# A change to a kernel

A Trainium2 kernel in raw Bass. Each change is traced through the code before it is run; then its result is given, and at the end why.

## The inputs

From the reference program:

~~~python
D_MODEL = 1024
BATCH = 1
SEQ = 512
DEPTH = 2
GRID_W = 64
CTX_LEN = 256
HEAD_DIM = 64
NA_HEADS = 8
NA_WIN_H = 8
NA_WIN_W = 16
GQA_Q_HEADS = 8
GQA_KV_HEADS = 2
GQA_REP = GQA_Q_HEADS // GQA_KV_HEADS
NA_WIDTH = NA_HEADS * HEAD_DIM
GQA_Q_WIDTH = GQA_Q_HEADS * HEAD_DIM
GQA_KV_WIDTH = GQA_KV_HEADS * HEAD_DIM
IN_SIZES = (NA_WIDTH, NA_WIDTH, NA_WIDTH, GQA_Q_WIDTH, GQA_KV_WIDTH, GQA_KV_WIDTH, D_MODEL, D_MODEL)
IN_COLS = sum(IN_SIZES)
IN_SPLITS = tuple(int(v) for v in np.cumsum(IN_SIZES)[:-1])
D_FF = -(-(8 * D_MODEL) // (3 * 256)) * 256
Q_BLOCK = 128
ROPE_THETA = 10000.0
EPS = 1e-6
SCALE = HEAD_DIM ** -0.5
DEPTH_2 = 1
CHUNK = 64
PLE_DIM = 256
D_MIX = D_MODEL
D_CONV = D_MIX // 2
D_LRU = D_MIX - D_CONV
CONV_HEADS = 8
LRU_HEADS = 8
LRU_HEAD_DIM = D_LRU // LRU_HEADS
CONV_WIDTH = 31
LRU_CONV_WIDTH = 4
LRU_C = 8.0
N_GROUPS = 4
EXPERTS_PER_GROUP = 8
N_EXPERTS = N_GROUPS * EXPERTS_PER_GROUP
TOP_K = 2
D_EXPERT = D_MODEL // 2
ROUTE_BLOCK = 128
def setup_inputs(seed=0):
    out = dict(first_inputs(seed))
    for name, value in second_inputs(seed + 1).items():
        if name != "x":
            out[name + "_2"] = value
    return out
def setup_inputs(seed=0):
    import zlib
    import numpy as np
    out = dict(_drawn_inputs(seed))
    spreads = {}
    factors = {'norm1': 4.526,
     'na_rpb': 4.149,
     'q_gain': 8.0,
     'k_gain': 8.0,
     'conv_dw_b_2': 2.967,
     'conv_ln_b_2': 3.854,
     'lru_b_r_2': 8.0,
     'lru_b_i_2': 13.361,
     'b_group_2': 4.986,
     'b_expert_2': 5.378,
     'g_ple_2': 7.754,
     'g_ple_proj_2': 2.884}
    for name, (base, spread) in spreads.items():
        noise = np.random.default_rng([zlib.crc32(name.encode()), seed]).standard_normal(out[name].shape)
        drawn = base * np.exp(spread * noise) if base else spread * noise
        out[name] = __import__('jax').numpy.asarray(drawn.astype(out[name].dtype))
    for name, factor in factors.items():
        out[name] = (out[name] * factor).astype(out[name].dtype)
    return out
~~~

## The kernel

This version passes the check below. Parts that the changes do not touch are left out, as marked.

~~~python
import concourse.bass as bass
from concourse import mybir
from contextlib import ExitStack
import numpy as np
P = 128
D = 1024
KD = D // P
NL, NC = 512, 256
T = NL + NC
LAYERS = 2
FF = 2816
KF = FF // P
# ... lines 13 to 16 left out
RING = 2
SLOT = KD * 256
KH = KF // 2
FFQ = (6, KH - 6)
# ... lines 21 to 26 left out
EVACUATION = {"mod_head": "-", "mod_rest": "-", "merge": "AAVVAAVV", "w_o": "V", "ffn_in0": "AV", "ffn_in1": "AV",
              "ffn_out0": "--VV", "ffn_out1": "--VV", "w_in2": "A", "w_out2": "V"}
DIRECT = ("mod_head", "mod_rest")
SLOT0 = {}
# ... lines 31 to 33 left out
for _l in range(LAYERS + 1):
    for _name, _count in layer_slots(_l) if _l < LAYERS else [("w_in2", 8), ("w_out2", 4)]:
        SLOT0[_l, _name] = len(CHUNKS)
# ... lines 37 to 54 left out
def splits(s):
    return sum(SPLIT[:s + 1])
# ... lines 57 to 80 left out
EVICTS = {"na": "AV", "ctx": "V", "gqa": "VAV"}
# ... lines 82 to 102 left out
def build(nc, stream, vecs, consts, xT, ctxT, bias, experts, router, router_b, lru_w, w_ple, pT, w_gate, out):
# ... lines 104 to 110 left out
    with es:
# ... lines 112 to 117 left out
        X = sb("X", [P, KD, T])
# ... lines 119 to 124 left out
        ring = at("ring", 0, RING * SLOT).rearrange("p (r n) -> p r n", n=SLOT)
        h_parts = at("h_parts", 4096, 2 * KD * T, f32r)
        B = at("first_block", B0, 26112)
        BR = at("half_slots", B0 + 22016, 4 * D, f32r)
# ... lines 129 to 142 left out
        tokens_up = at("tokens_up", 14336 + 24576, 3 * D, f32r)
# ... lines 144 to 158 left out
        fg = sb("final_and_mix_gain", [P, KD])
# ... lines 160 to 162 left out
        def view(t, at, *shape):
            n = int(np.prod(shape))
            ap = t[:, at:at + n]
            return ap.rearrange("p (a b) -> p a b", b=shape[-1]) if len(shape) == 2 else ap
        HS = [view(h_parts, i * KD * T, KD, T) for i in range(2)]
        SR = [view(BR, i * 2 * D, 2, D) for i in range(2)]
        KU = view(BR, 256, 5, T)
        KL = [view(kn_low, 0, 4, T)[:, t, :] for t in range(4)] + [kg_low[:, :]]
        KNA, Y = view(B, 0, 4, T), view(B, 3072, 8, T)
        QNA, QG = view(B, 3072, 4, T), view(B, 6144, 4, T)
        KG = view(B, 9216, 1, T)
        V = view(B, 9984, 6, 640)
        RAWH, SQH, NGH, CGH = (view(B, 13824 + i * 1536, 2, T) for i in range(4))
        PBN, PTN = view(B, 13824, 3, 512), view(B, 15360, 2, 1024)
        VS, BIAS = view(B, 17408, 3, 512), view(B, 19200, 4, 768)
        PTG, PBG = view(B, 13824, 2, 2 * T), view(B, 19200, 3, T)
# ... lines 179 to 181 left out
        RAW, SQ, CG = view(B, 0, 2, T), view(B, 1536, 2, T), view(B, 3072, 2, T)
        NG = SQ
        TM = view(B, 4608, 4, T)
# ... lines 185 to 192 left out
        H2 = [view(h2_parts, i * KD * NL, KD, NL) for i in range(2)]
        MIX = [view(mix_up, 0, KD, NL), view(mix_low, 0, KD, NL)]
        ps = [es.enter_context(nc.psum_tensor(f"ps{i}", [P, 1024], fp32)) for i in range(4)]
# ... lines 196 to 206 left out
        loaded = [sem(f"slot{r}_loaded") for r in range(RING)]
        steps = sem("steps_done")
# ... lines 209 to 221 left out
        hi_done = sem("upper_parts_ready")
        lo_done = sem("both_parts_ready")
# ... lines 224 to 276 left out
        WP = view(scr, 5120, 2, D)
# ... lines 278 to 286 left out
        def token_part(x, c, q):
            if x == 0 and c < 3:
                return tokens_up[:, c * D + q * 4 * P:c * D + (q + 1) * 4 * P].rearrange("p (a b) -> p a b", a=2)
# ... lines 290 to 293 left out
            at = (c - 2) * D + q * 4 * P
# ... lines 295 to 335 left out
            return (PBN if ALL_PAIRS[u // 2][1][0] else PBG)[:, u % 3, :]
        def p_turned(g):
            return (PTN if ALL_PAIRS[g][1][0] else PTG)[:, g % 2, :]
        def score_cols(g):
            pair = ALL_PAIRS[g][1]
            at = 512 * (g % 2) if kind(pair) != "gqa" else 0
            return slice(at, at + width(pair))
        def scores_free(g):
            near = [kind(ALL_PAIRS[x][1]) for x in (g, g - 1) if x >= 0]
            return 2 * g if "gqa" in near else 2 * g - 2
        def bias_rows(h, qb):
            at = 19200 + 768 * (h % 4) + 256 * (0, 1, 1, 2)[qb]
            return B[:, 18944:2 * at - 18944].rearrange("p (two n) -> p two n", two=2)[:, :, 0:256]
        def in_grid(ap):
            return ap.rearrange("p (r b c) -> p b r c", r=8, b=8)
        def in_blocks(ap):
            return ap.rearrange("p (b r c) -> p b r c", b=8, r=8)
        def updating_step(n, m):
            if n % 2:
                return 2 * SLOT0[n // 2, "w_o"] + m
            return 2 * SLOT0[n // 2 - 1, "ffn_out1"] + 4 * (m // 2) + 2 + m % 2
        def raw_half(s):
# ... lines 358 to 365 stand in the diff
            if isinstance(i, int):
                return evacuated(who, s + per * i)
            return (evacuated(who, s + per) - evacuated(who, s)) * i + evacuated(who, s)
        @block.sync
        def _(sp):
            def load(n, i=0):
                m = n - RING
                if m >= 0 and SPLIT[2 * m]:
                    sp.wait_ge(lo_done, 8 * i + splits(2 * m + 1))
                elif m >= 0:
                    sp.wait_ge(steps, 8 * i + (2 * m + 2))
                k = CHUNKS[n]
                sp.dma_start(ring[:, n % RING, 0:k * 256],
                             stream[ds(4 * i + n, 1), :, 0:k * 256].rearrange("a p n -> p (a n)"))\
                  .then_inc(loaded[n % RING], 16)
            def load_phase(n0, count):
                for n in range(n0, n0 + min(count, 4)):
                    load(n)
                rounds = count // 4 - 1
                if rounds > 0:
                    with sp.Fori(1, 1 + rounds) as i:
# ... lines 387 to 390 left out
            def load_at(n, i):
                m = n + 4 - RING
                if SPLIT[2 * m]:
                    sp.wait_ge(lo_done, 8 * i + (splits(2 * m + 1) - 8))
                else:
                    sp.wait_ge(steps, 8 * i + (2 * m - 6))
                k = CHUNKS[n]
                sp.dma_start(ring[:, n % RING, 0:k * 256],
                             stream[ds(4 * i + n, 1), :, 0:k * 256].rearrange("a p n -> p (a n)"))\
                  .then_inc(loaded[n % RING], 16)
# ... lines 401 to 403 left out
            load_phase(SLOT0[2, "w_in2"], 8)
            load_phase(SLOT0[2, "w_out2"], 4)
            sp.wait_ge(steps, 2 * N_STREAM)
# ... lines 407 to 420 left out
            for k in range(KD):
                sp.wait_ge(x_upd, 9 + k)
                sp.dma_start(out[k * P:(k + 1) * P, :], X[:, k, 0:NL]).then_inc(xo, 16)
            sp.wait_ge(xo, 16 * KD)
        @block.tensor
        def _(pe):
            def wait_slot(n, extra=0):
                pe.wait_ge(loaded[n % RING], 16 * (n // RING + 1) + extra)
            def wait_half(s, extra=0):
                u = previous_user(s)
                if u:
                    pe.wait_ge(evac[u[0]], u[1] + extra)
            def half_free(s, per=0, i=0):
                if isinstance(i, int):
                    wait_half(s + per * i)
                else:
                    who, count = previous_user(s + per)
                    inc = evacuated(who, s + per) - evacuated(who, s)
                    pe.wait_ge(evac[who], inc * i + (count - inc))
            def product(s, parts, nt, per=0, i=0, tile=0, start=True, stop=True, ready=None):
                pe.wait_ge(lo_done, per * i + splits(s))
                last_k = CHUNKS[s // 2] - 1
                for k in range(last_k + 1):
                    if ready:
                        ready(k)
                    for a, b in pieces(nt):
                        for n, (x, y) in enumerate(((0, 0), (0, 1), (1, 0))):
# ... lines 448 to 459 stand in the diff
            kept = []
            def mod_turn():
                tile, l = kept[-1]
                pe.wait_ge(mod_kept, len(kept))
                for half in range(2):
                    c = 768 + 96 * l + 2 * (tile + half)
                    last = nc.tensor.matmul(ps[3][:, c:c + 2], mrow[:, half * P:(half + 1) * P], fold, start=True, stop=True)
                last.then_inc(mod_turned, 1)
            def mod_slot(n, tile, l, first=False):
                if not first:
                    mod_turn()
                wait_slot(n)
                w = ring[:, n % RING, :].rearrange("p (k n) -> p k n", n=256)
                for k in range(KD):
                    g = 32 * (k % 4)
                    last = nc.tensor.matmul(ps[3][g:g + 32, 512:768], sc2[:, k, :], w[:, k, :], start=k < 4, stop=k >= 4)
                last.then_inc(steps, 2)
                kept.append((tile, l))
            def spread_sum(n, nt):
                pe.wait_ge(summed, 7 * n + 7)
                pe.wait_ge(squared, 8 * n + 8)
# ... lines 481 to 494 left out
            for l in range(LAYERS):
# ... lines 496 to 531 left out
                for j in range(18):
                    s = s0 + j
                    wait_half(s)
                    product(s, HS, ntq if j < 4 or 10 <= j < 14 else T, ready=h_tile(2 * l) if j == 0 else None)
# ... lines 536 to 545 left out
                NP = len(pairs)
# ... lines 547 to 625 left out
                for i in range(NP + 2):
                    ready = range(len(EVICTS[kind(pairs[i - 1])])) if 1 <= i <= NP else []
                    wide = i < NP and kind(pairs[i]) == "gqa"
                    if wide:
                        turn(i - 1, ready[:1])
                    if i < NP:
                        scores(i)
                    if not wide:
                        turn(i - 1, ready[:1])
# ... lines 635 to 640 left out
                    turn(i - 1, ready[1:])
# ... lines 642 to 644 left out
                def merge_round(i):
                    for j in range(4):
                        for half in range(2):
                            s = s0 + 2 * j + half
                            half_free(s, 8, i)
                            if j % 2 == 0:
                                product(s, HS, nt, 8, i)
                            else:
                                tile = 0 if j == 1 else 4
                                first = isinstance(i, int) and half == 0
                                product(s, YS2, nt, 8, i, tile,
                                        ready=(lambda k: pe.wait_ge(y_lo, 16 * l + tile + k + 1)) if first else None)
# ... lines 657 to 660 left out
                for j in range(8):
                    wait_half(s0 + j)
                    product(s0 + j, MS2, nt, ready=(lambda k: pe.wait_ge(y_lo, 16 * l + 9 + k)) if j == 0 else None)
                spread_sum(2 * l + 1, nt)
                for hf in range(2):
                    s0 = 2 * SLOT0[l, f"ffn_in{hf}"]
                    def ffn_in_slots(j0, j1, i=0):
                        for j in range(2 * j0, 2 * j1):
                            half_free(s0 + j, 4, i)
                            product(s0 + j, HS, nt, 4, i, ready=h_tile(2 * l + 1) if hf == 0 and j == 0 else None)
# ... lines 671 to 675 left out
                    def ffn_out_round(i):
                        for j in range(4):
# ... lines 678 to 680 left out
                            product(s0 + j, GS, nt, 4, i, FFQ[0] * (j // 2), start=j < 2, stop=j >= 2,
                                    ready=(lambda k: pe.wait_ge(gs_lo, done + FFQ[0] * (j // 2) + k + 1)) if first else None)
# ... lines 683 to 697 left out
            def first_tiles(k):
# ... lines 699 to 701 left out
            def before_last(k):
# ... lines 703 to 715 left out
            def convolve(n):
                t = PE_CONV[n]
                pe.wait_ge(scaled, SCALED["u", t])
                for d in range(TAPS):
                    c = n * TAPS + d
                    pe.wait_ge(diag, c + 1)
                    nc.tensor.matmul(ps[n][:, NL:2 * NL], DG[c], UC[:, t, d:d + NL], start=d == 0,
                                     stop=d == TAPS - 1).then_inc(conv_p, 1)
            def conv_mean():
                pe.wait_ge(gact, 8)
                pe.wait_ge(conv_k, 3)
                pe.wait_ge(conv_kp, 1)
                for t in range(4):
                    last = nc.tensor.matmul(ps[2][:, 0:NL], onesm, CV[:, t, :], start=t == 0, stop=t == 3)
                last.then_inc(lnm, 1)
            def conv_variance():
                for t in range(4):
                    pe.wait_ge(lns, t + 1)
                    last = nc.tensor.matmul(ps[3][:, 0:NL], onesm, TH[:, t, :], start=t == 0, stop=t == 3)
                last.then_inc(lnm, 1)
            s0 = 2 * SLOT0[2, "w_in2"]
# ... lines 737 to 746 stand in the diff
                    conv_mean()
                if j == 12:
                    conv_variance()
            s0 = 2 * SLOT0[2, "w_out2"]
            for j in range(8):
                s = s0 + j
                wait_half(s)
                product(s, MIX, NL, ready=(lambda k: pe.wait_ge((mix_loc, mix_lo)[k // 4], k % 4 + 1)) if j == 0 else None)
            spread_sum(4, NL)
            pe.wait_ge(r_in, 32)
            pe.wait_ge(h2, 8)
            for c in range(4):
                for k in range(KD):
                    last = nc.tensor.matmul(ps[3][:, c * 64:c * 64 + NR], H[:, k, c * P:(c + 1) * P], WR[:, k, :],
                                            start=k == 0, stop=k == KD - 1)
            last.then_inc(rl, 1)
            for c in range(3):
                if c < 2:
                    wait_half(2 * N_STREAM + c)
                for k in range(KD):
                    last = nc.tensor.transpose(ps[c][:, k * P:(k + 1) * P], H[:, k, c * P:(c + 1) * P], ident)
# ... lines 768 to 807 left out
            with pe.Fori(0, total) as i:
# ... lines 809 to 831 left out
                for kk in range(2):
                    q = 8 + 2 * kk
                    pe.wait_ge(m_load[q // 2], 32 * i + 32)
                    for k in range(2):
                        for n in range(2):
                            for x in range(2):
                                w = MR[:, q + x, k * D + 512 * n:k * D + 512 * n + 512]
# ... lines 839 to 886 left out
        def _(act):
            act.dma_start(vec[:, :], vecs).then_inc(inputs, 16)
            act.dma_start(cst[:, :], consts).then_inc(inputs, 16)
            for k in range(KD):
                act.dma_start(X[:, k, 0:NL], xT[k * P:(k + 1) * P, :]).then_inc(x_loaded, 16)
                act.dma_start(X[:, k, NL:T], ctxT[k * P:(k + 1) * P, :]).then_inc(x_loaded, 16)
# ... lines 893 to 896 left out
            def keep_mod(n):
                act.wait_ge(steps, 2 * n + 2)
                act.activation(mrow[:, :], ps[3][:, 512:768], ACT.Copy).then_inc(mod_kept, 1)
            def squares(n, nt, tiles=range(KD)):
                for m in tiles:
# ... lines 902 to 911 left out
                    act.activation(CGS[n][:, m % 2, 0:nt], X[:, m, 0:nt], ACT.Square).then_inc(squared, 1)
# ... lines 913 to 915 left out
            def upper_h(l, which, nt):
                n = 2 * l + which
                for k in range(KD):
# ... lines 919 to 925 left out
                    if k % 2:
                        last.then_inc(h_sum, 1)
                        act.wait_ge(h_sum, 4 * n + k // 2 + 1)
                        last = act.activation(HS[0][:, k, 0:nt], TM[:, k % 4, 0:nt], ACT.Copy)
                    last.then_inc(h_hi, 1)
            def upper(s, per=0, i=0):
                if not is_split(s):
                    return
                act.wait_ge(loaded[(s // 2) % RING], 4 * per * i + 16 * (s // 4 + 1))
                act.wait_ge(steps, per * i + (s - 1))
                act.activation(part(0, s), raw_half(s), ACT.Copy).then_inc(hi_done, 1)
            def gained(m):
                act.wait_ge(evac["V"], evacuated("V", updating_step(4, m)))
                act.wait_ge(small_q, LAYERS + 1)
                act.activation(H2[0][:, m, :], X[:, m, 0:NL], ACT.Copy, scale=fg[:, m:m + 1]).then_inc(y2_hi, 1)
                if m >= 2:
                    act.wait_ge(both_sums, 2 * m - 2)
                act.activation(SQP[:, m % 2, :], X[:, m, 0:NL], ACT.Square).then_inc(both_sq, 1)
                act.activation(SQP[:, 2 + m % 2, :], X[:, m, 0:NL], ACT.Square, scale=vcol("final_norm", m))\
# ... lines 945 to 947 left out
            for l in range(LAYERS):
                ntq = T if l == 0 else NL
                if l == 0:
                    upper(2 * SLOT0[0, "gq"])
                    upper(2 * SLOT0[0, "gq"] + 1)
                root(2 * l, T)
                upper_h(l, 0, T)
                def step_done(s):
                    upper(s + 2)
                    act.wait_ge(steps, s + 1)
                def keep_head(t):
# ... lines 959 to 964 left out
                    act.activation(RAWH[:, t % 2, 0:nt], ps[s % 2][:, 0:nt], ACT.Copy).then_inc(evac["A"], 1)
# ... lines 966 to 972 left out
                def keep_v_features(j, s):
# ... lines 974 to 980 left out
                    act.activation(RAWH[:, (j + 1) % 2, 0:T], ps[s % 2][:, 0:T], ACT.Copy).then_inc(evac["A"], 1)
                def keep_v(j):
# ... lines 983 to 985 left out
                    last = act.activation(V[:, :, at:at + P], ps[2][:, 0:T].rearrange("p (c n) -> p c n", n=P), ACT.Copy)
                    if j:
                        last = act.activation(VS[:, :, at:at + P], ps[3][:, 0:3 * P].rearrange("p (c n) -> p c n", n=P),
                                              ACT.Copy)
# ... lines 990 to 997 left out
                for j in range(4):
                    step_done(s + j)
                    act.activation(KNA[:, j, :], ps[(s + j) % 2][:, 0:T], ACT.Copy).then_inc(evac["A"], 1)
# ... lines 1001 to 1003 left out
                for j in range(4):
                    step_done(s + j)
                    act.activation(QNA[:, j, 0:ntq], ps[(s + j) % 2][:, 0:ntq], ACT.Copy, scale=QSCALE)\
# ... lines 1007 to 1014 left out
                NP = len(pairs)
                g0 = G0[l]
                slot = SLOT0[l, "mod_rest"]
                def upper_k(t):
                    src = KNA[:, t, :] if t < 4 else KG[:, 0, :]
                    act.activation(KU[:, t, :], src, ACT.Copy).then_inc(k_hi, 1)
                def keep_turned(i, groups):
                    for n in groups:
                        j = GROUP0[g0 + i] + n
                        if GROUP_BY[j] == "A":
                            act.wait_ge(s_tr, j + 1)
                            act.activation(p_turned(g0 + i)[:, 512 * n:512 * n + 512],
                                           ps[2][:, 512 * (j % 2):512 * (j % 2) + 512], ACT.Copy).then_inc(s_pt["A"], 1)
                def soften(i, half):
# ... lines 1029 to 1035 left out
                    act.activation(p_rows(u)[:, 0:width(pairs[i])], ps[half][:, score_cols(g)], ACT.Exp,
                                   bias=small[:, 0, u % 8:u % 8 + 1], scale=-1.0 if kind(pairs[i]) == "na" else 1.0,
                                   accum_out=small[:, 1, u % 8:u % 8 + 1]).then_inc(s_exp, 1)
                act.wait_ge(g_q, 5 * (l + 1))
                act.wait_ge(steps, 2 * SLOT0[l, "mod_rest"])
                upper_k(0)
                for i in range(NP + 2):
                    ready = range(len(EVICTS[kind(pairs[i - 1])])) if 1 <= i <= NP else []
                    wide = i < NP and kind(pairs[i]) == "gqa"
                    if not wide:
                        keep_turned(i - 1, ready[:1])
# ... lines 1047 to 1049 left out
                    keep_turned(i - 1, ready if wide else ready[1:])
                    if i >= 2:
# ... lines 1052 to 1055 left out
                        act.activation(yn[:, :, :], ps[3][:, 2 * P * (g % 2):2 * P * (g % 2) + 2 * P], ACT.Copy)\
# ... lines 1057 to 1064 left out
                upper(s0)
                upper(s0 + 1)
                act.wait_ge(s_y, g0 + NP)
                for k in range(KD):
                    act.activation(YS2[0][:, k, 0:nt], Y[:, k, 0:nt], ACT.Copy).then_inc(y_hi, 1)
                def gates(i):
                    for j in range(4):
                        for half in range(2):
                            s = s0 + 2 * j + half
                            upper(s + 2, 8, i)
                            if j % 2:
                                continue
                            act.wait_ge(steps, 8 * i + (s + 1))
# ... lines 1078 to 1085 left out
                act.wait_ge(steps, 2 * SLOT0[l, "w_o"])
                for k in range(KD):
                    act.wait_ge(merged, 8 * l + k + 1)
                    act.activation(MS2[0][:, k, 0:nt], M[:, k, 0:nt], ACT.Copy).then_inc(y_hi, 1)
                for m in range(KD):
                    upper(2 * SLOT0[l, "w_o"] + m + 2)
# ... lines 1092 to 1094 left out
                for hf in range(2):
                    s0 = 2 * SLOT0[l, f"ffn_in{hf}"]
                    done = (2 * l + hf) * KH
                    def hidden(j0, j1, i=0):
                        for j in range(j0, j1):
                            s = s0 + 2 * j
                            upper(s + 2, 4, i)
                            act.wait_ge(steps, 4 * i + (s + 1))
                            if j >= 2:
                                act.wait_ge(gs_lo, 2 * i + (done + j - 1))
                            act.activation(RAW[:, j % 2, 0:nt], ps[0][:, 0:nt], ACT.Silu).then_inc(evac["A"], 1)
                            upper(s + 3, 4, i)
                            act.wait_ge(evac["V"], ev("V", s + 1, 4, i))
                            if isinstance(i, int):
                                dst, src = GS[0][:, j, 0:nt], RAW[:, j % 2, 0:nt]
                            else:
                                dst, src = GS[0][:, ds(2 * i + j, 1), 0:nt], RAW[:, j % 2:j % 2 + 1, 0:nt]
                            act.activation(dst, src, ACT.Copy).then_inc(gs_hi, 1)
                    hidden(0, 3)
                    with act.Fori(0, (KH - 3) // 2) as i:
                        hidden(3, 5, i)
                    s0 = 2 * SLOT0[l, f"ffn_out{hf}"]
                    if hf == 0:
                        for j in range(16):
                            upper(s0 + j + 2)
                    else:
                        for j in range(16):
                            upper(s0 + j + 2)
                            if j % 4 >= 2 and l == 0:
                                squares(2, T, [2 * (j // 4) + j % 2])
                            elif j % 4 >= 2:
                                gained(2 * (j // 4) + j % 2)
# ... lines 1127 to 1146 stand in the diff
                    act.wait_ge(scaled, SCALED[{"g": "u", "v": "u", "x": "x", "l": "l"}[kind], t])
                act.activation(RW[:, i % 4, :], ps[s % 2][:, 0:NL], ACT.Copy).then_inc(evac["A"], 1)
            def conv_gate(i):
                act.wait_ge(scaled, SCALED[MIX_HALVES[i]])
                act.activation(RW[:, i % 4, :], RW[:, i % 4, :], ACT.Sigmoid).then_inc(sig_ok, 1)
            def lru_gelu(t):
                act.wait_ge(scaled, SCALED["l", t])
                act.activation(in_grid(GL[:, t, :]), in_blocks(RW[:, (12 + t) % 4, :]), ACT.Gelu_apprx_tanh).then_inc(gl_ok, 1)
            def diagonal(c):
                t, d = PE_CONV[c // TAPS], c % TAPS
                act.activation(DG[c], ident, ACT.Copy, scale=vcol("conv_w", 4 * d + t)).then_inc(diag, 1)
            def first_taps(t):
                act.wait_ge(scaled, SCALED["u", t])
                act.activation(CV[:, t, :], UC[:, t, 0:NL], ACT.Identity, scale=vcol("conv_w", t), bias=vcol("conv_b", t))\
                   .then_inc(tap_a, 1)
                if t == 2:
                    act.wait_ge(conv_k, 1)
                act.activation(CVB[t % 2], UC[:, t, 1:1 + NL], ACT.Copy, scale=vcol("conv_w", 4 + t)).then_inc(tap_a, 1)
            def first_short_taps():
                for t in range(4):
                    act.wait_ge(scaled, SCALED["x", t])
                    act.activation(XR[:, t, :], XL[:, t, 0:NL], ACT.Identity, scale=vcol("lru_w", t), bias=vcol("lru_b", t))\
# ... lines 1169 to 1176 left out
            act.activation(RS, ps[2][:, 0:NL], ACT.Copy).then_inc(rs_kept, 1)
            act.activation(RS1, ps[2][:, NL:2 * NL], ACT.Copy).then_inc(rs_kept, 1)
# ... lines 1179 to 1202 left out
            for t in range(4):
                act.wait_ge(gact, 2 * t + 1)
                act.activation(TH[:, t, :], LA[:, t, :], ACT.Tanh, scale=lam8[:, 6, t:t + 1]).then_inc(lth, 1)
            for t in range(4):
                act.wait_ge(lth, t + 1)
                act.activation(LA[:, t, :], LA[:, t, :], ACT.Exp, scale=lam8[:, 7, t:t + 1]).then_inc(lexp, 1)
# ... lines 1209 to 1220 left out
            act.activation(LNR, ps[3][:, 0:NL], ACT.Sqrt, bias=epsc[:, 0:1], scale=2.0).then_inc(lnr, 1)
            raw(13)
            for t in range(4):
                act.wait_ge(lnn, t + 1)
                act.activation(CV[:, t, :], CV[:, t, :], ACT.Silu, scale=vcol("ln_g", t), bias=vcol("ln_b", t))\
                   .then_inc(yconv, 1)
                act.wait_ge(yconv, t + 1)
                act.activation(in_blocks(MIX[0][:, t, :]), in_grid(CV[:, t, :]), ACT.Copy).then_inc(mix_hi, 1)
            def lru_upper(t):
                act.wait_ge(ylru, t + 1)
                act.activation(in_blocks(MIX[0][:, 4 + t, :]), in_grid(LH[:, t, :]), ACT.Copy).then_inc(mix_hi, 1)
# ... lines 1232 to 1241 left out
            for m in range(KD):
                upper(2 * SLOT0[2, "w_out2"] + m + 2)
                squares(4, NL, [m])
            root(4, NL)
            for c in range(4):
# ... lines 1247 to 1251 left out
                for q in range(2):
                    act.activation(token_part(0, c, q), ps[c % 3][:, 512 * q:512 * q + 512].rearrange("p (a b) -> p a b", a=2),
                                   ACT.Copy).then_inc(htk_a, 1)
            act.wait_ge(r_ok, 1)
            total = act.value_load(total_i[0:1, 0:1], min_val=PAIRS, max_val=PAIRS * (NL // CAP))
            def gathered(half, n):
                act.wait_ge(m_xg, 2 * n + (half - 1))
                act.activation(XT[:, half, :], ps[0][:, 512 * half:512 * half + 512], ACT.Copy).then_inc(m_xt, 1)
            def keep_tokens(n):
                act.wait_ge(m_tt, 2 * n)
                act.activation(scr[:, 512:1024], ps[0][:, 512:1024], ACT.Copy).then_inc(m_xga, 1)
            def slot_weights(n):
                act.wait_ge(m_selt, n)
                act.activation(SELT, ps[3][:, 0:512], ACT.Copy, accum_out=wslot[:, 0:1]).then_inc(m_w, 1)
# ... lines 1266 to 1269 left out
            with act.Fori(0, total) as i:
# ... lines 1271 to 1274 left out
                act.activation(scr[:, 3072:3584], ps[3][:, 512:1024], ACT.Copy).then_inc(m_gk, 1)
                act.wait_ge(m_w, i + 1)
                act.wait_ge(m_steps, 12 * i + 12)
                act.activation(YP[0], ps[2][:, :].rearrange("p (a b) -> p a b", a=2), ACT.Copy, scale=wslot[:, 0:1])\
# ... lines 1279 to 1285 left out
            for m in range(KD):
                squares(5, NL, [m])
                act.wait_ge(e_pe, m + 1)
                act.activation(EB[:, m, :], ps[m % 2][:, 0:NL], ACT.Copy).then_inc(e_k, 1)
# ... lines 1290 to 1303 left out
        def _(pool):
# ... lines 1305 to 1316 left out
            def lower(s, per=0, i=0):
                if not is_split(s):
                    return
                pool.wait_ge(hi_done, per * i + splits(s))
                nc.gpsimd.tensor_tensor(part(1, s), raw_half(s), part(0, s).bitcast(fp32), ALU.subtract)\
                    .then_inc(lo_done, 1)
            def lower_h(n, nt):
                for k in range(1, KD, 2):
                    pool.wait_ge(h_hi, 8 * n + k + 1)
                    nc.gpsimd.tensor_tensor(HS[1][:, k, 0:nt], TM[:, k % 4, 0:nt], HS[0][:, k, 0:nt].bitcast(fp32),
                                            ALU.subtract).then_inc(h_lop, 1)
# ... lines 1328 to 1341 left out
            for l in range(LAYERS):
# ... lines 1343 to 1348 left out
                for j in range(18):
# ... lines 1350 to 1352 left out
                    if j == 8:
                        pool.wait_ge(g_q, 5 * (l + 1))
                        nc.gpsimd.memset(B[:, 18944:19200], 0.0).then_inc(no_bias, 1)
# ... lines 1356 to 1358 left out
                NP = len(pairs)
                g0 = G0[l]
                def query_parts(i):
# ... lines 1362 to 1368 left out
                    nc.gpsimd.tensor_tensor(q_parts[:, 2 + g % 2, :], src, q_parts[:, g % 2, :].bitcast(fp32),
                                            ALU.subtract).then_inc(q_lo, 1)
# ... lines 1371 to 1373 left out
                pool.wait_ge(steps, 2 * SLOT0[l, "mod_rest"])
# ... lines 1375 to 1405 left out
                    s0 = 2 * SLOT0[l, f"ffn_out{hf}"]
                    if hf == 0:
                        for j in range(16):
                            lower(s0 + j + 2)
                    else:
                        for j in range(16):
                            if j < 14:
                                lower(s0 + j + 2)
                            if j % 4 >= 2 and l == 0:
                                sum_squares(2, T, [2 * (j // 4) + j % 2])
                            if j >= 14:
                                lower(s0 + j + 2)
            s0 = 2 * SLOT0[2, "w_in2"]
            pool.wait_ge(steps, s0)
            nc.gpsimd.memset(WB, 0.0).then_inc(wb_zero, 1)
            pool.wait_ge(wb_zero, 1)
            for j in range(2):
                lower(s0 + j + 2)
            for j in range(8):
                lo = (j % 2) * HD
                for g in range(2):
# ... lines 1427 to 1432 stand in the diff
                sum_squares(4, NL, [m])
                lower(2 * SLOT0[2, "w_out2"] + m + 2)
            for n in (5, 6):
                sum_squares(n, NL)
        @block.vector
        def _(dve):
            def rstd(n, nt):
                dve.wait_ge(rooted, n + 1)
                nc.vector.reciprocal(rms[:, 0:nt // P], rms[:, 0:nt // P]).then_inc(rstd_ok, 1)
                dve.wait_ge(rstd_ok, 2 * n + 1)
                c = nt // P
                nc.vector.tensor_tensor(NGS[n][:, 1, 0:nt].rearrange("p (c n) -> p c n", n=P),
                                        ident[:, None, :].to_broadcast([P, c, P]),
                                        rms[:, 0:c, None].to_broadcast([P, c, P]), ALU.mult).then_inc(rstd_ok, 1)
                dve.wait_ge(spread, n + 1)
            def times_rstd(n, nt):
                l, which = n // 2, n % 2
                rstd(n, nt)
                dve.wait_ge(mod_ready, n + 1)
                def kinds():
                    return [(kind, a, b) for kind, (a, b) in enumerate(((0, NL), (NL, nt))) if a < b]
                def lower_h(k):
                    dve.wait_ge(h_hi, 8 * n + k + 1)
                    for kind, a, b in kinds():
                        last = nc.vector.scalar_tensor_tensor(out=HS[1][:, k, a:b], in0=TM[:, k % 4, a:b],
                                                              scalar=mod[:, 48 * l + 24 * which + k, kind:kind + 1],
                                                              in1=HS[0][:, k, a:b].bitcast(fp32), op0=ALU.add,
                                                              op1=ALU.subtract)
                    last.then_inc(h_lov, 1)
                for k in range(KD):
                    if k >= 4:
                        dve.wait_ge((h_lov, h_lop)[k % 2], 4 * n + (k - 4) // 2 + 1)
                    for kind, a, b in kinds():
                        last = nc.vector.scalar_tensor_tensor(out=TM[:, k % 4, a:b], in0=X[:, k, a:b],
# ... lines 1467 to 1488 left out
            def mod_gain(l, which):
                for kind in range(2):
                    a = 48 * l + 24 * which + 8
                    ins = nc.vector.scalar_tensor_tensor(out=amod[:, 2 * l + which, :, kind], in0=mod[:, a:a + 8, kind],
                                                         scalar=1.0, in1=vcol(f"norm{which + 1}{l}", 0, 8),
                                                         op0=ALU.add, op1=ALU.mult)
                    ins.then_inc(mod_ready, 1) if kind else None
            dve.wait_ge(inputs, 32)
            nc.vector.tensor_tensor(fg[:, :], vcol("final_norm", 0, KD), vcol("g_mix", 0, KD), ALU.mult).then_inc(small_q, 1)
            for l in range(LAYERS):
                nc.vector.tensor_scalar(qg8[:, l:l + 1], vcol(f"q_gain{l}"), QSCALE, None, ALU.mult).then_inc(small_q, 1)
            for n in range(8):
                dve.wait_ge(steps, 2 * n + 2)
# ... lines 1502 to 1505 left out
            for l in range(LAYERS):
# ... lines 1507 to 1535 left out
                NP = len(pairs)
                g0 = G0[l]
                def lower_k(t):
                    dve.wait_ge(k_hi, 5 * l + t + 1)
                    nc.vector.tensor_tensor(KL[t], KNA[:, t, :] if t < 4 else KG[:, 0, :], KU[:, t, :].bitcast(fp32),
                                            ALU.subtract).then_inc(k_lo, 1)
# ... lines 1542 to 1548 left out
                def largest(i, half):
# ... lines 1550 to 1556 left out
                    if kind(pairs[i]) == "na":
# ... lines 1558 to 1561 left out
                        nc.vector.tensor_tensor_reduce(out=xs, in0=xs, in1=bias_rows(h, qb), scale=-1.0, scalar=3e38,
                                                       op0=ALU.add, op1=ALU.min, accum_out=top).then_inc(s_mx, 1)
                    else:
                        nc.vector.tensor_reduce(top, x, AX.X, ALU.max, negate=True).then_inc(s_mx, 1)
                lower_k(0)
                for i in range(NP + 2):
                    ready = range(len(EVICTS[kind(pairs[i - 1])])) if 1 <= i <= NP else []
                    wide = i < NP and kind(pairs[i]) == "gqa"
                    if wide:
                        keep_turned(i - 1, ready[:1])
# ... lines 1572 to 1574 left out
                    keep_turned(i - 1, ready[1:] if wide else ready)
# ... lines 1576 to 1590 left out
                def lower_y(parts, src, first):
                    for k in range(KD):
                        dve.wait_ge(y_hi, first + k + 1)
                        nc.vector.tensor_tensor(parts[1][:, k, 0:nt], src[:, k, 0:nt], parts[0][:, k, 0:nt].bitcast(fp32),
                                                ALU.subtract).then_inc(y_lo, 1)
                lower_y(YS2, Y, 16 * l)
                def products(i):
                    for j in (1, 3):
                        for half in range(2):
                            s = s0 + 2 * j + half
                            dve.wait_ge(steps, 8 * i + (s + 1))
# ... lines 1602 to 1616 left out
                def update(s, g0, m):
                    dve.wait_ge(steps, s + 1)
                    for kind, (a, b) in enumerate(((0, NL), (NL, nt))):
# ... lines 1620 to 1622 left out
                        last = nc.vector.scalar_tensor_tensor(out=X[:, m, a:b], in0=ps[s % 2][:, a:b], scalar=gate,
                                                              in1=X[:, m, a:b], op0=ALU.mult, op1=ALU.add)
# ... lines 1625 to 1628 left out
                for hf in range(2):
                    s0 = 2 * SLOT0[l, f"ffn_in{hf}"]
                    done = (2 * l + hf) * KH
                    def hidden(j0, j1, i=0):
                        for j in range(j0, j1):
                            s = s0 + 2 * j + 1
                            dve.wait_ge(steps, 4 * i + (s + 1))
# ... lines 1636 to 1644 left out
                            nc.vector.tensor_tensor(dst, g, hi.bitcast(fp32), ALU.subtract).then_inc(gs_lo, 1)
# ... lines 1646 to 1649 left out
                    for j in range(4):
                        for half in range(2):
                            update(s0 + 4 * j + 2 + half, 40, 2 * j + half)
                            if l == 1 and hf == 1:
                                m = 2 * j + half
                                dve.wait_ge(y2_hi, m + 1)
                                nc.vector.scalar_tensor_tensor(out=H2[1][:, m, :], in0=X[:, m, 0:NL], scalar=fg[:, m:m + 1],
                                                               in1=H2[0][:, m, :].bitcast(fp32), op0=ALU.mult,
                                                               op1=ALU.subtract).then_inc(y2_lo, 1)
# ... lines 1659 to 1663 left out
            def link(ins):
                links[0] += 1
                ins.then_inc(chain, 1)
                dve.wait_ge(chain, links[0])
            def plain_norm(n, name):
                rstd(n, NL)
                for k in range(KD):
                    nc.vector.scalar_tensor_tensor(out=H[:, k, 0:NL], in0=X[:, k, 0:NL], scalar=vcol(name, k),
# ... lines 1672 to 1706 left out
                for d in range(first, last):
                    src, w = UC[:, t, d:d + NL], vcol("conv_w", 4 * d + t)
                    dst = (CV[:, t, :], CVB[t % 2])[d % 2]
                    if d < 4:
                        dve.wait_ge(tap_a, (1, 3, 9)[t] + d % 2)
                    else:
                        dve.wait_ge(conv_t, taps[0] - 1)
                    nc.vector.scalar_tensor_tensor(out=dst, in0=src, scalar=w, in1=dst, op0=ALU.mult, op1=ALU.add)\
                        .then_inc(conv_t, 1)
                    taps[0] += 1
                if last == TAPS:
                    dve.wait_ge(conv_t, taps[0])
                    nc.vector.tensor_tensor(CV[:, t, :], CV[:, t, :], CVB[t % 2], ALU.add).then_inc(conv_k, 1)
                    kept[0] += 1
            def short_convolution():
                for e in range(1, LTAPS):
                    for t in range(4):
                        if e == 1:
                            dve.wait_ge(tap_a, 4 + t + 1)
                        else:
                            dve.wait_ge(xr_t, 4 * (e - 2) + t + 1)
# ... lines 1728 to 1734 stand in the diff
                half = RW[:, i % 4, :]
                if i == 4:
                    nc.vector.memset(XL[:, :, 0:LTAPS - 1], 0.0)
                if kind in "gl":
                    nc.vector.tensor_tensor(half, half, RS, ALU.mult).then_inc(scaled, 1)
                elif kind == "x":
                    nc.vector.tensor_tensor(in_grid(XL[:, t, LTAPS - 1:LTAPS - 1 + NL]), in_blocks(half), in_blocks(RS),
                                            ALU.mult).then_inc(scaled, 1)
                else:
                    gate_half = RW[:, (i - 1) % 4, :]
                    dve.wait_ge(sig_ok, (1, 2, 4, 3)[t])
                    nc.vector.tensor_tensor(gate_half, gate_half, RS, ALU.mult).then_inc(scaled, 1)
                    dve.wait_ge(scaled, SCALED["s", t])
                    nc.vector.tensor_tensor(in_grid(UC[:, t, TAPS - 1:TAPS - 1 + NL]), in_blocks(half), in_blocks(gate_half),
                                            ALU.mult).then_inc(scaled, 1)
            scale_half(0)
            scale_half(1)
            convolve(0, 2, 10)
            scale_half(2)
            scale_half(3)
            convolve(0, 10, 17)
# ... lines 1756 to 1794 left out
            for t in range(4):
                dve.wait_ge(mix_hi, t + 1)
                nc.vector.tensor_tensor(in_blocks(MIX[1][:, t, :]), in_grid(CV[:, t, :]),
                                        in_blocks(MIX[0][:, t, :].bitcast(fp32)), ALU.subtract).then_inc(mix_loc, 1)
# ... lines 1799 to 1808 left out
            for t in range(4):
                dve.wait_ge(mix_hi, 4 + t + 1)
                nc.vector.tensor_tensor(in_blocks(MIX[1][:, 4 + t, :]), in_grid(LH[:, t, :]),
                                        in_blocks(MIX[0][:, 4 + t, :].bitcast(fp32)), ALU.subtract).then_inc(mix_lo, 1)
            dve.wait_ge(steps, 2 * SLOT0[2, "w_out2"])
            for m in range(KD):
                nc.vector.scalar_tensor_tensor(out=X[:, m, 0:NL], in0=X[:, m, 0:NL], scalar=vcol("final_norm", m), in1=RS1,
                                               op0=ALU.mult, op1=ALU.mult).then_inc(xr_ok, 1)
            for m in range(KD):
                s = 2 * SLOT0[2, "w_out2"] + m
                dve.wait_ge(steps, s + 1)
                dve.wait_ge(xr_ok, m + 1)
                nc.vector.tensor_tensor(X[:, m, 0:NL], ps[s % 2][:, 0:NL], X[:, m, 0:NL], ALU.add).then_inc(evac["V"], 1)
# ... lines 1822 to 1833 left out
            def hottest(hot, vals, eq, cand, top, best, n):
                link(nc.vector.tensor_reduce(top, vals, AX.X, ALU.max))
                link(nc.vector.tensor_tensor(eq, vals, over(top, n), ALU.is_equal))
                idx = eidx[:, 0:n][:, None, :].to_broadcast([P, 4, n])
                link(nc.vector.scalar_tensor_tensor(out=cand, in0=eq, scalar=100.0, in1=idx, op0=ALU.mult,
                                                    op1=ALU.subtract))
                link(nc.vector.tensor_reduce(best, cand, AX.X, ALU.max))
# ... lines 1841 to 1847 left out
            nc.vector.tensor_tensor(GSH, g4, over(gmax, NG4), ALU.subtract).then_inc(re1, 1)
# ... lines 1849 to 1857 left out
            nc.vector.tensor_tensor(dif, m2, m1, ALU.subtract).then_inc(re1, 1)
            def lower_tokens(c):
                for q in range(2):
# ... lines 1861 to 1864 left out
                    if n == 2:
                        nc.vector.tensor_tensor(low, whole.rearrange("p (a b) -> p a b", a=2),
                                                token_part(0, c, q).bitcast(fp32), ALU.subtract).then_inc(htk_v, 1)
                    else:
                        nc.vector.tensor_tensor(low, whole.rearrange("p (a b) -> p a b", a=4),
                                                tokens_up[:, c * D + q * 512:c * D + q * 512 + 512].bitcast(fp32)
                                                .rearrange("p (a b) -> p a b", a=4), ALU.subtract).then_inc(htk_v, 1)
# ... lines 1872 to 1874 left out
            link(nc.vector.tensor_reduce(gsum, GSH, AX.X, ALU.add))
# ... lines 1876 to 1889 left out
            link(nc.vector.tensor_reduce(gmax[:, 0:1], cnt, AX.X, ALU.max))
# ... lines 1891 to 1893 left out
            link(nc.vector.tensor_reduce(gmax[:, 1:2], passes, AX.X, ALU.add))
# ... lines 1895 to 1927 left out
            with dve.Fori(0, total) as i:
# ... lines 1929 to 1932 left out
                nc.vector.scalar_tensor_tensor(out=YP[1], in0=ps[2][:, :].rearrange("p (a b) -> p a b", a=2),
                                               scalar=wslot[:, 0:1], in1=YP[0].bitcast(fp32), op0=ALU.mult,
                                               op1=ALU.subtract).then_inc(m_ysv, 1)
                keep_tokens(i + 2)
                for m in range(KD):
                    dve.wait_ge(m_sc, 8 * i + (m + 1))
                    nc.vector.tensor_tensor(X[:, m, 0:NL], scatter_bank(m), X[:, m, 0:NL], ALU.add).then_inc(m_add, 1)
# ... lines 1940 to 1949 left out
            for m in range(KD):
# ... lines 1951 to 1953 left out
                nc.vector.tensor_tensor(X[:, m, 0:NL], X[:, m, 0:NL], PG[:, m % 2, :], ALU.add).then_inc(x_upd, 1)
            rstd(6, NL)
            for k in range(KD):
                nc.vector.scalar_tensor_tensor(out=X[:, k, 0:NL], in0=X[:, k, 0:NL], scalar=vcol("g_final", k),
# ... lines 1958 to 1962 left out
def lay_out(x):
# ... lines 1964 to 1970 left out
    for l in range(LAYERS):
# ... lines 1972 to 1979 left out
        gq = gq.reshape(D, 8, HD)[:, order].reshape(D, 512)
# ... lines 1981 to 1986 left out
        pb = slots(x["w_pb"][l].reshape(8, HD, D)[order].reshape(512, D))
        put(l, "merge", [b[j:j + 1] for j in range(4) for b in (ga, pa, gb, pb)])
        put(l, "w_o", [slots(x["w_o"][l])])
        wf = x["w_ffn_in"][l].reshape(D, 2, KF, P).transpose(0, 2, 1, 3).reshape(D, KF * 256)
        wo = x["w_ffn_out"][l].reshape(2, KH * P, D)
# ... lines 1992 to 2013 left out
    w = x["w_in_2"][0].reshape(D, 4, 4, P)
    put(2, "w_in2", [slots(np.concatenate([w[:, "vgxl".index(kind), t] for kind, t in MIX_HALVES], axis=1))])
# ... lines 2016 to 2019 left out
    experts = np.concatenate([chunks(x["w1_2"][0], D, 4), chunks(x["w3_2"][0], D, 4), chunks(x["w2_2"][0], D // 2, 2)],
# ... lines 2021 to 2039 left out
def constants():
# ... lines 2041 to 2044 left out
    c[:, 128:256] = 1.0 / D
# ... lines 2046 to 2062 left out
def kernel(**inputs):
# ... lines 2064 to 2069 left out
    outT = nc.dram_tensor("outT", (D, NL), fp32, kind="ExternalOutput").ap()
# ... lines 2071 to 2073 left out
~~~

## The check

Each version is built for the chip and then run in the instruction-level simulator with its race detector on. The run must end, and the outputs must be finite and agree with the reference within bounds. A version can fail by a data race, a semaphore race, a deadlock, NaN or inf, wrong values, a read of memory that it has not written, or a refusal by the build. The simulator fills memory that was never written with NaN and refuses most reads of bytes that still belong to an earlier tile.

## Change 1, to the kernel above

~~~diff
--- before.py
+++ after.py
@@ -358,8 +358,6 @@
             n = s // 2
             w = ring[:, n % RING, 0:CHUNKS[n] * 256].rearrange("p (k n) -> p k n", n=256)
             return w[:, :, (s % 2) * P:(s % 2 + 1) * P]
-        def gained_half(s):
-            return view(B, 22016 + (s % 2) * D, KD, P)
         def part(x, s):
             return SR[x][:, s % 2, 0:CHUNKS[s // 2] * P].rearrange("p (k n) -> p k n", n=P)
         def ev(who, s, per=0, i=0):
@@ -448,12 +446,6 @@
                             last = nc.tensor.matmul(ps[s % 2][:, a:b], part(x, s)[:, k, :], parts[y][:, tile + k, a:b],
                                                     start=start and k == 0 and n == 0,
                                                     stop=stop and k == last_k and n == 2)
-                last.then_inc(steps, 1)
-            def plain_product(s):
-                pe.wait_ge(lo_done, splits(s))
-                for k in range(KD):
-                    last = nc.tensor.matmul(ps[s % 2][:, 0:NL], gained_half(s)[:, k, :], X[:, k, 0:NL], start=k == 0,
-                                            stop=k == KD - 1)
                 last.then_inc(steps, 1)
             def h_tile(n):
                 return lambda k: pe.wait_ge((h_lov, h_lop)[k % 2], 4 * n + k // 2 + 1)
@@ -737,10 +729,7 @@
             for j in range(16):
                 s = s0 + j
                 wait_half(s)
-                if j < 4:
-                    product(s, H2, NL, ready=(first_tiles, before_last)[j] if j < 2 else None)
-                else:
-                    plain_product(s)
+                product(s, H2, NL, ready=(first_tiles, before_last)[j] if j < 2 else None)
                 if j == 11:
                     lru_gates()
                     convolve(0)
@@ -1127,20 +1116,9 @@
             act.wait_ge(lam_a, 1)
             act.activation(lam8[:, 1, :], lam8[:, 0, :], ACT.Exp).then_inc(lam_e, 1)
             s0 = 2 * SLOT0[2, "w_in2"]
-            def gained_weights(s):
-                act.wait_ge(loaded[(s // 2) % RING], 16 * (s // 4 + 1))
-                act.wait_ge(steps, s - 1)
-                act.wait_ge(lo_done, splits(s - 1))
-                for k in range(KD):
-                    ins = act.activation(gained_half(s)[:, k, :], raw_half(s)[:, k, :], ACT.Copy, scale=fg[:, k:k + 1])
-                    if k >= KD - 2:
-                        ins.then_inc((hi_done, lo_done)[k - KD + 2], 1)
             def raw(i):
                 s = s0 + i
-                if 2 <= i < 14:
-                    gained_weights(s + 2)
-                else:
-                    upper(s + 2)
+                upper(s + 2)
                 act.wait_ge(steps, s + 1)
                 if i >= 4:
                     kind, t = MIX_HALVES[i - 4]
@@ -1427,6 +1405,7 @@
                     pool.dma_start(WB[lo:lo + HD, g, j // 2, lo:lo + HD], lru_w[g, j]).then_inc(wb_in, 16)
             pool.dma_start(WR[:, :, :].rearrange("p k n -> p (k n)"), router).then_inc(r_in, 16)
             pool.dma_start(rb[:, :], router_b).then_inc(r_in, 16)
+            pool.wait_ge(lo_done, splits(s0 + 15))
             for j in range(16, 18):
                 lower(s0 + j)
             for m in range(KD):
@@ -1728,7 +1707,13 @@
                         nc.vector.scalar_tensor_tensor(out=XR[:, t, :], in0=XL[:, t, e:e + NL], scalar=vcol("lru_w", 4 * e + t),
                                                        in1=XR[:, t, :], op0=ALU.mult, op1=ALU.add)\
                             .then_inc(xr_t if e < LTAPS - 1 else lconv, 1)
+            def lower_weights(s):
+                dve.wait_ge(hi_done, splits(s))
+                dve.wait_ge(lo_done, splits(s - 1))
+                nc.vector.tensor_tensor(part(1, s), raw_half(s), part(0, s).bitcast(fp32), ALU.subtract).then_inc(lo_done, 1)
             def scale_half(i):
+                if 2 <= i < 14:
+                    lower_weights(2 * SLOT0[2, "w_in2"] + i + 2)
                 kind, t = MIX_HALVES[i]
                 dve.wait_ge(evac["A"], evacuated("A", 2 * SLOT0[2, "w_in2"] + i))
                 dve.wait_ge(rs_kept, 1)
~~~

### Trace

1. The diff, hunk by hunk.
 - `gained_half` goes; it viewed `B` columns 22016 + (s%2)*1024.
 - `plain_product` goes, and with it its `lo_done` wait and its `steps` increment.
 - The tensor loop over 16 halves of `w_in2` now calls `product(s, H2, NL, ...)` for every j.
 - ScalarE loses `gained_weights`, with its waits on `loaded`, `steps`, `lo_done` and its increments of `hi_done` and `lo_done`; `raw(i)` always calls `upper(s + 2)`.
 - GpSimd gains `pool.wait_ge(lo_done, splits(s0 + 15))`.
 - VectorE gains `lower_weights`, called at the head of `scale_half(i)` for i = 2 to 13.

2. Which half is made by whom? Upper parts: halves s0 and s0+1 come from the last `ffn_out1` trips (`upper(s0 + j + 2)`, j = 14, 15). `raw(0)` to `raw(15)` make s0+2 to s0+17. Lower parts: GpSimd does s0 and s0+1 at j = 14, 15, then s0+2 and s0+3 in `for j in range(2): lower(s0 + j + 2)`. VectorE does i+2 for i = 2..13, so s0+4 to s0+15. GpSimd does s0+16 and s0+17. Each half has one upper and one lower, with no gap and no double.

3. Do the counts still match `splits`? The removed code added one to `hi_done` and one to `lo_done` per half 4..15. Now `upper` adds one to `hi_done`, and `lower_weights` adds one to `lo_done`. `upper` is guarded by `is_split(s)`, whose body is left out. The removed `plain_product` waited for `splits(s)`, and its maker added one each time, so the counts agree with these halves being marked split. Totals are unchanged.

4. Memory of the parts. `BR` is `B0 + 22016`, 4*1024 wide; `SR[0]` is its first 2048 columns and `SR[1]` the next 2048. The old gained halves lay in exactly `SR[0]`. The new `part(1, s)` for 4..15 uses `SR[1]`, in `B` columns 24064 to 26111, inside `B`'s 26112. Could another buffer occupy `SR[1]` meanwhile? GpSimd writes `SR[1]` for s0+2, s0+3 and again for s0+16, s0+17, at both ends of the interval. Placement of some temporaries is left out, so an overlap between those times is not visible.

5. Overwrite of `part(0, s)`, s = s0+4. `upper` waits `steps >= s - 1` = s0+3, so products through s0+2 have finished, the last user of that parity. VectorE's or GpSimd's read of `part(0, s-2)` preceded its `lo_done`, which product s-2 waited for. Middle s0+10: steps s0+9, product s0+8 finished. Last s0+15: product s0+13 finished. For `part(1, s)`, VectorE waits `hi_done >= splits(s)`, which ScalarE raises only after the same `steps` wait. Both buffers are covered.

6. Ring reads. ScalarE waits `loaded` and then raises `hi_done`; VectorE reads `raw_half(s)` after that. The refill waits `lo_done >= splits(2m+1)`, raised after both halves' subtracts, each of which follows its upper copy. So the next load cannot overtake a reader.

7. Semaphore order on `lo_done`. GpSimd raises it for s0+3, then VectorE for s0+4, which first waits `lo_done >= splits(s - 1)`. Each later VectorE increment waits for the one before. At the far end, could GpSimd's s0+16 increment overtake VectorE's s0+15? `hi_done` for s0+16 needs `steps >= s0+15`, meaning only that product s0+14 finished, so that wait alone would not order them. The added wait for `splits(s0 + 15)` closes this. `hi_done` stays with ScalarE alone.

8. Operands. `lower_weights` takes fp32 ring data and the fp32 view of `part(0, s)`, both SBUF tensors over all 128 partitions, and writes SBUF: the form GpSimd's `lower` uses. Both inputs start in the same quadrant, so the Trainium skill's two-quadrant hang on VectorE does not arise. `product` receives `part(...)` and `H2`, as it did for j < 4.

9. Values. `H2` is `X` scaled by `fg`, split into two parts; the removed route scaled the weights by `fg` and multiplied by `X`. The sum over k is the same product. The split keeps three of four cross terms, as elsewhere.

10. Is `H2` intact until j = 15? All eight tiles are written in the `ffn_out1` update, and the waits `first_tiles` and `before_last` at j = 0, 1 precede later products on the in-order tensor queue. The old code read `H2` only through j = 3. Whether `UC`, `CV`, `TH` or another temporary shares `h2_parts` lies in left-out allocation lines, so no overlap is shown.

11. Deadlock: the new edge. Product j (4..15) needs `lower_weights` at the head of `scale_half(j - 2)`, and so all earlier VectorE work. `raw(j)` needs product j. A cycle needs VectorE, before `scale_half(j - 2)`, to wait on work that itself waits for product j, such as ScalarE work issued after `raw(j)`. First trips: `raw(0)` to `raw(3)` use products 0..3, lowered by GpSimd, so none needs `lower_weights`. For j = 4, VectorE runs `scale_half(0)`, `scale_half(1)`, `convolve(0, 2, 10)` first. `scale_half(1)` needs `sig_ok` 1, already forced before `raw(4)` by its wait on `SCALED["u", t]`. `convolve(0, 2, 10)` needs `tap_a` 2, raised by `first_taps(0)`. Its position relative to `raw(4)` is in left-out lines; no cycle can be shown.

12. Middle and end. j = 6 needs VectorE past `convolve(0, 10, 17)`, whose taps wait only on VectorE's `conv_t`. After j = 11 the tensor queue stops for `convolve(0)` and `conv_mean`. `raw(11)` needs only products through 11, which finished before the stop, so `scale_half(10)` and `scale_half(11)` can run and lower s0+12 and s0+13. `conv_variance` follows product 12; `raw(13)` follows the square root of its output and needs product 13, lowered in `scale_half(11)`. Product 14 needs `scale_half(12)`, whose evacuation is `raw(12)`. Product 15 needs `scale_half(13)`, fed by `raw(13)`. No cycle appears on the printed lines.

13. PSUM. Both routes write `ps[s % 2][:, 0:NL]` after the same `wait_half`; `convolve` uses columns NL to 2*NL, another bank. The last matmul still raises `steps`.

14. GpSimd's added wait follows its `WB`, `WR` and `rb` transfers, so those are not delayed. After it stand `lower(s0 + 16)` and the `squares` work, all needed later than half 15.

15. Weighing. No fault is certain or shown. The riskiest new access is VectorE's write of `part(1, s)`, closed by `dve.wait_ge(hi_done, splits(s))` together with the `steps` wait in `upper`; the handover back is closed by the added `lo_done` wait. Remaining doubts are the unseen place of `first_taps(0)` and the life of `H2`. The forecast is a pass.

Verdict before the run: it passes the check (chance of passing: 77 in 100).

### Result

The version passed the check. It also gave the right result on a Trainium2 chip.

## Why change 1 passed

A near version failed with a semaphore race:

~~~text
SemaphoreRace: SP (I-595) waits for semaphore $118 both_parts_ready >= 284, which can be met by DVE (I-18206) (incremented it to 283), DVE (I-18226) (incremented it to 284) and also by DVE (I-18206) (incremented it to 283), Pool (I-15981) (incremented it to 285): on hardware the wait may pass after either.
~~~

From that version to this one:

~~~diff
--- before.py
+++ after.py
@@ -1406,4 +1406,5 @@
             pool.dma_start(WR[:, :, :].rearrange("p k n -> p (k n)"), router).then_inc(r_in, 16)
             pool.dma_start(rb[:, :], router_b).then_inc(r_in, 16)
+            pool.wait_ge(lo_done, splits(s0 + 15))
             for j in range(16, 18):
                 lower(s0 + j)
@@ -1712,6 +1713,6 @@
                 nc.vector.tensor_tensor(part(1, s), raw_half(s), part(0, s).bitcast(fp32), ALU.subtract).then_inc(lo_done, 1)
             def scale_half(i):
-                if 3 <= i < 15:
-                    lower_weights(2 * SLOT0[2, "w_in2"] + i + 1)
+                if 2 <= i < 14:
+                    lower_weights(2 * SLOT0[2, "w_in2"] + i + 2)
                 kind, t = MIX_HALVES[i]
                 dve.wait_ge(evac["A"], evacuated("A", 2 * SLOT0[2, "w_in2"] + i))
~~~

The easiest place to break is the end of the `lo_done` handover. VectorE now raises `lo_done` for halves s0+4 to s0+15, and GpSimd raises it for s0+16 and s0+17. GpSimd's `lower` waits only for `hi_done`. In the near version ScalarE raises that for s0+16 once `steps` reaches s0+15, when product s0+14 is done, so VectorE's subtract for s0+15, at the head of `scale_half(14)`, may still be pending. The removed `gained_weights` raised `lo_done` on ScalarE itself, ahead of `upper(s0 + 16)`, and so protected this.

The near version lacks `pool.wait_ge(lo_done, splits(s0 + 15))`. Its message shows SP's wait for 284 met either by DVE's 283 and 284, or by DVE's 283 with a Pool increment. Likely 284 belongs to s0+15 and Pool's to s0+16. That wait guards SP's refill of the ring slot that VectorE still reads as `raw_half(s)`. The message gives the fault: the wait can be met by either set of increments, and on hardware it may pass after either.

The added wait puts Pool after s0+15. The other end is ordered by `dve.wait_ge(lo_done, splits(s - 1))`. The other difference, `i + 1` becoming `i + 2`, lowers the same halves one `scale_half` earlier; neither edit is shown run alone, but no printed line shows the shift ordering Pool.

The trace in hindsight. The forecast was right. Step 7 decided it: it asked whether the s0+16 increment could overtake s0+15, found that the wait on `steps` alone would not order them, and named the added wait, which the near version lacks. Steps 4, 10 and 11 left doubts on unprinted lines: what shares `SR[1]` and `h2_parts`, and where `first_taps(0)` stands. The simulator pass settles those for the checked run: no race, deadlock or wrong value came from them. The chip result was reported separately and was also right. Step 3 relied on `is_split`, whose body is left out, and step 10 on the bodies of `first_tiles` and `before_last`.

To carry over. When the increments of one counting semaphore move from one engine to another, check both ends of the handover: where a wait counts the last increment of the engine before but not the first increment of the engine that resumes counting, that first increment must be ordered after the last increment of the engine before it, or after the waits that count that increment, since waiting for its own input need not imply either.
